# A change to a kernel

A Trainium2 kernel in raw Bass. Each change is traced through the code before it is run; then its result is given, and at the end why.

## The inputs

From the reference program:

~~~python
D_MODEL = 1024
BATCH = 1
SEQ = 256
DEPTH = 2
GRID_W = 64
HEAD_DIM = 64
N_HEADS_TOTAL = D_MODEL // HEAD_DIM
GROUP_HEADS = N_HEADS_TOTAL // 4
GROUP_KV_HEADS = GROUP_HEADS // 2
GQA_GROUP = GROUP_HEADS // GROUP_KV_HEADS
MIX_WIDTH = 4 * GROUP_HEADS * HEAD_DIM
ROPE_THETA = 10000.0
NORM_EPS = 1e-6
Q_BLOCK = 128
NEG_INF = -1e30
NA_WIN_ROWS = 8
NA_WIN_COLS = 16
MLA_Q_RANK = D_MODEL // 4
MLA_KV_RANK = D_MODEL // 8
MLA_NOPE = HEAD_DIM
MLA_ROPE = HEAD_DIM // 2
MLA_V = HEAD_DIM
SW_WINDOW = 128
D_FF = 2816
CONV_W = 3
SPLIT_SIZES = (
    GROUP_HEADS * HEAD_DIM, GROUP_HEADS * HEAD_DIM, GROUP_HEADS * HEAD_DIM,
    MLA_Q_RANK, MLA_KV_RANK, MLA_ROPE,
    GROUP_HEADS * HEAD_DIM, GROUP_KV_HEADS * HEAD_DIM, GROUP_KV_HEADS * HEAD_DIM,
    GROUP_HEADS * HEAD_DIM, GROUP_KV_HEADS * HEAD_DIM, GROUP_KV_HEADS * HEAD_DIM,
)
IN_COLS = sum(SPLIT_SIZES)
HEAD_DIM_2 = D_MODEL // 16
SB_HEADS = 6
ML_HEADS = 6
SG_GROUPS = 4
IN_WIDTH = sum(IN_SIZES)
def setup_inputs(seed=0):
    out = dict(first_inputs(seed))
    for name, value in second_inputs(seed + 1).items():
        if name != "x":
            out[name + "_2"] = value
    return out
def setup_inputs(seed=0):
    import zlib
    import numpy as np
    out = dict(_drawn_inputs(seed))
    spreads = {}
    factors = {'mla_q_gain': 2.866,
     'ax_q_gain': 3.139,
     'ax_k_gain': 3.065,
     'sw_sink': 8.0,
     'conv_b': 4.167,
     'norm1_g_2': 4.338,
     'sb_qn_g_2': 8.0,
     'sb_kn_g_2': 8.0,
     'ml_conv_b_2': 8.0,
     'ml_i_b_2': 64.0,
     'sg_vn_g_2': 8.0,
     'sg_b_2': 8.0,
     'out_g_2': 5.346,
     'norm2_g_2': 8.0}
    for name, (base, spread) in spreads.items():
        noise = np.random.default_rng([zlib.crc32(name.encode()), seed]).standard_normal(out[name].shape)
        drawn = base * np.exp(spread * noise) if base else spread * noise
        out[name] = jnp.asarray(drawn.astype(out[name].dtype))
    for name, factor in factors.items():
        out[name] = (out[name] * factor).astype(out[name].dtype)
    return out
~~~

## The kernel

This version passes the check below. Parts that the changes do not touch are left out, as marked.

~~~python
from collections import namedtuple
from contextlib import ExitStack
import numpy as np
import concourse.bass as bass
from concourse import mybir
F32 = mybir.dt.float32
F32R = mybir.dt.float32r
BF16 = mybir.dt.bfloat16
U32 = mybir.dt.uint32
ALU = mybir.AluOpType
ACT = mybir.ActivationFunctionType
AX = mybir.AxisListType.X
P = 128
T = 256
NT = T // P
D = 1024
KD = D // P
L = 2
HD = 64
# ... lines 20 to 28 left out
NF = FF // P
# ... lines 30 to 34 left out
PH = 8
TOPK = 16
NKEY = 128
def plan_of(sizes):
    plan, at = {}, 0
# ... lines 40 to 48 left out
def build(nc, a, out, dbg=None, blocks=(1, 2)):
    with ExitStack() as ctx:
# ... lines 51 to 57 left out
        ARENA_N = 45824
        HT_AT = ARENA_N
        arena_bytes = -(-nc.sbuf_base // 32) * 32
        ARENA = sb("ARENA", [P, ARENA_N + 2 * KD * T])
        part_tensors = {}
        bank = [ctx.enter_context(nc.psum_tensor(f"bank{i}", [P, 512], F32)) for i in range(8)]
# ... lines 64 to 70 stand in the diff
            if name not in semaphores:
                semaphores[name] = nc.alloc_semaphore(name, row_loaded[-1].num + 1 + len(semaphores))
                numbers_used.add(semaphores[name].num)
            return semaphores[name]
# ... lines 75 to 87 left out
        ident = const("ident")
        def arena(at, n, parts=P):
            assert at + n <= ARENA_N + 2 * KD * T, (at, n)
            return ARENA[0:parts, at:at + n]
        def shaped(at, *shape):
            n = int(np.prod(shape))
            ap = arena(at, n)
            strides = [int(np.prod(shape[i + 1:])) for i in range(len(shape))]
            return view(ap, *zip(strides, shape))
# ... lines 97 to 104 left out
        def mm3(out_ap, w_hi, w_lo, x_hi, x_lo, start, stop):
            mm = nc.tensor.matmul
# ... lines 107 to 133 left out
        def post_norm(turn, done, out_bank, gain, gain_sem, mg, junk):
# ... lines 135 to 137 left out
            def act(act):
                act.wait_ge(*done)
                for t in range(NT):
                    for n in range(2):
                        if n == 1:
                            act.wait_ge(S(tag + "_scaled"), before + 2 * t + 1)
                        nc.scalar.activation(junk[:, 2 * t + n, :], out_bank[t][n][:, :], ACT.Square, scale=D ** -0.5,
                                             accum_out=ss[:, 2 * t + n:2 * t + n + 1]).then_inc(S(tag + "_squares"), 1)
# ... lines 146 to 153 left out
            def dve(dve):
                dve.wait_ge(*done)
# ... lines 156 to 164 left out
                for t in range(NT):
                    dve.wait_ge(S(tag + "_rstd"), before_x + t + 1)
                    nc.vector.scalar_tensor_tensor(X[:, t, :], mg[:, t, :], rstd[:, t:t + 1], X[:, t, :],
                                                   ALU.mult, ALU.add).then_inc(S(tag + "_x"), 1)
# ... lines 169 to 175 left out
        def pre_norm(tag, x_ready, l, which, xn, banks_read=None, first=4, turn=0, late=False):
# ... lines 177 to 180 left out
            def act_squares(act):
                for t in range(NT):
                    if x_ready:
                        act.wait_ge(*x_ready(t))
                    nc.scalar.activation(xn[:, t, :], X[:, t, :], ACT.Square, scale=D ** -0.5,
                                         accum_out=ss[:, t:t + 1]).then_inc(S(tag + "_squares"), 1)
# ... lines 187 to 202 left out
            def dve_low(dve, k0=0, k1=KD):
                for k in range(k0, k1):
                    dve.wait_ge(S(tag + "_hi"), before_k + k + 1)
                    nc.vector.scalar_tensor_tensor(HT_LO[:, k, :], bank[(k + first) % 8][:, 0:T], gain(k), HT_HI[:, k, :],
                                                   ALU.mult, ALU.subtract).then_inc(S(tag + "_lo"), 1)
# ... lines 208 to 228 left out
        def ring_linear(tag, w_view, raw_at, unit_at, chunks, ring):
            n_units = KD * len(chunks)
            def unit(n):
# ... lines 232 to 245 left out
            def high(act, n):
# ... lines 247 to 251 left out
                nc.scalar.copy(unit(n)[0], raw(n)).then_inc(S(tag + "_hi"), 1)
            def low(dve, n):
                dve.wait_ge(S(tag + "_hi"), n + 1)
                nc.vector.tensor_tensor(unit(n)[1], raw(n), unit(n)[0], ALU.subtract).then_inc(S(tag + "_lo"), 1)
# ... lines 256 to 272 left out
        def gated_ffn(tag, l, at, x_low):
# ... lines 274 to 298 left out
            def sp_down_early(sp):
                for s in range(2):
                    load_down(sp, s, s)
                sp.dma_start(arena(conv_at, NF * 8), a["conv_params"][l, :, :]).then_inc(s_("conv_loaded"), 16)
            def sp_rest(sp):
                with sp.Fori(1, NF // 2) as it:
                    for s in range(2):
                        j = it * 2 + s
                        sp.wait_ge(s_("up_lo"), it * 8 + 4 * (s - 1))
                        load_up(sp, j, s)
                        sp.wait_ge(s_("down_lo"), it * 4 + 2 * (s - 1))
                        load_down(sp, j, s)
            def pe_early(pe):
                pe.sem_inc(s_("up_used"), 2)
                pe.sem_inc(s_("down_used"), 2)
            def pe(pe):
                def up(s, j, first=False):
                    pe.wait_ge(s_("ubank_free"), j)
                    for u in range(4):
                        pe.wait_ge(s_("up_lo"), j * 4 + (u - 3))
                        side, half = u // 2, u % 2
# ... lines 320 to 352 left out
            def act_split_up(act, s, j, turn):
                act.wait_ge(s_(f"up_loaded{s}"), turn)
                act.wait_ge(s_("up_used"), j)
                for u in range(4):
                    nc.scalar.copy(up_hi[s][u], up_raw[s][:, u, :]).then_inc(s_("up_hi"), 1)
            def act_split_down(act, s, j, turn):
                act.wait_ge(s_(f"down_loaded{s}"), turn)
                act.wait_ge(s_("down_used"), j)
                for n in range(2):
                    nc.scalar.copy(down_hi[s][n], down_raw[s][:, n, :]).then_inc(s_("down_hi"), 1)
            def act_early(act):
                act.sem_inc(s_("ubank_free"), 2)
# ... lines 365 to 367 left out
            def act(act, fill):
# ... lines 369 to 378 left out
                def gelu(s, j):
                    act.wait_ge(s_("conv_ready"), j)
                    nc.scalar.activation(ge[s], cc[s][:, 0, :], ACT.Gelu_apprx_tanh).then_inc(s_("gelu_ready"), 1)
# ... lines 382 to 410 left out
            def dve_split_down(dve, s, j):
                for n in range(2):
                    dve.wait_ge(s_("down_hi"), j * 2 + (n - 1))
                    nc.vector.tensor_tensor(down_lo[s][n], down_raw[s][:, n, :], down_hi[s][n],
                                            ALU.subtract).then_inc(s_("down_lo"), 1)
# ... lines 416 to 456 left out
            return stage(sp_up_early=sp_up_early, sp_down_early=sp_down_early, sp_rest=sp_rest, pe_early=pe_early, pe=pe, act_early=act_early, act=act,
                         dve_early=dve_early, dve=dve, out_bank=[[bank[2 * t + n] for n in range(2)] for t in range(NT)],
                         done=(s_("down_used"), NF + 2))
# ... lines 460 to 471 left out
        def first_layers():
# ... lines 473 to 501 left out
            xn = shaped(post_gain_at + 2 * D, NT, D)
# ... lines 503 to 527 left out
            def mixing(l):
# ... lines 529 to 598 left out
                def act(act):
# ... lines 600 to 608 left out
                    def lat_squares():
                        act.drain()
                        for t in range(NT):
                            nc.scalar.activation(junk, z[:, t, B_CQ:B_CQ + 256], ACT.Square, accum_out=ssB[:, t:t + 1])
                            act.drain()
                            last = nc.scalar.activation(junk[:, 0:128], z[:, t, B_CKV:B_CKV + 128], ACT.Square,
                                                        accum_out=ssB[:, 2 + t:3 + t])
# ... lines 616 to 641 left out
                    def exps(h):
# ... lines 643 to 698 left out
                def dve(dve):
# ... lines 700 to 751 left out
                    def scaled(h):
# ... lines 753 to 755 left out
                        if masked[h]:
# ... lines 757 to 760 left out
                            add = bias[:, i, :, :] if kind == "na" else const("mask_sw", (T, NT), (1, T))
# ... lines 762 to 771 left out
                    def normalised(h):
# ... lines 773 to 777 left out
                        nc.vector.reciprocal(sums[:, h, :], sums[:, h, :]).then_inc(s_("att_recip"), 1)
# ... lines 779 to 781 left out
                    def low_part(pair):
                        dve.wait_ge(s_("att_hi"), pair + 1)
                        nc.vector.tensor_tensor(HT_LO[:, pair, :], bank[4 + pair % 2][:, 0:T], HT_HI[:, pair, :],
                                                ALU.subtract).then_inc(s_("att_lo"), 1)
# ... lines 786 to 825 left out
                def pe(pe):
# ... lines 827 to 859 left out
                    def scores(h):
# ... lines 861 to 875 left out
                    def turn(h):
# ... lines 877 to 1064 left out
            return ring
        def second_layers(ring):
# ... lines 1067 to 1073 stand in the diff
            heads_at = region(HEADS_AT, *[6 * T] * 4, NT * 384, NT * NH6 * 65, T, 4)
            sb_hi, sb_lo, ml_hi, ml_lo = [view(parts(at, 6 * T), (T, 6), (1, T)) for at in heads_at[0:4]]
            sbv = shaped(heads_at[4], NT, 384)
            vaug = shaped(heads_at[5], NT, NH6, 65)
            m_row, m_rows = ARENA[0:NH6, heads_at[6]:heads_at[6] + T], arena(heads_at[6], T)
            sgb = arena(heads_at[7], 4)
            z_at, qkc_at, qkm_at, sq_at, svg_at, conv_at, ifb_at = region(WQ_AT, NT * Z2, 6 * T, 6 * T, NT * 768, 256, 32, 2)
# ... lines 1081 to 1085 left out
            xn = shaped(XN_AT, NT, D)
# ... lines 1087 to 1116 left out
            def mixing_in(l, ring):
# ... lines 1118 to 1130 left out
                def unit(n):
# ... lines 1132 to 1139 left out
                def high(act, n):
# ... lines 1141 to 1145 left out
                    nc.scalar.copy(unit(n)[0], raw(n)).then_inc(S("in2_hi"), 1)
                def low(dve, n):
                    dve.wait_ge(S("in2_hi"), n + 1)
                    nc.vector.tensor_tensor(unit(n)[1], raw(n), unit(n)[0], ALU.subtract).then_inc(S("in2_lo"), 1)
# ... lines 1150 to 1188 left out
                def sb_high(act, g):
                    act.wait_ge(S("sb_turned"), 6)
                    nc.scalar.copy(sb_hi[:, g, :], bank[4 + g % 3][:, g // 3 * T:(g // 3 + 1) * T]).then_inc(S("sb_high"), 1)
                def sb_low(dve, g):
                    dve.wait_ge(S("sb_high"), 6)
                    nc.vector.tensor_tensor(sb_lo[:, g, :], bank[4 + g % 3][:, g // 3 * T:(g // 3 + 1) * T], sb_hi[:, g, :],
                                            ALU.subtract).then_inc(S("sb_low"), 1)
                def act(act, attend):
                    for n in range(UNITS, n_units):
# ... lines 1198 to 1223 left out
                        if (c, k) == (8, 7):
                            act.wait_ge(S("m_ready"), 1)
                            nc.scalar.activation(row(6), row(6), ACT.Exp, scale=-1.0).then_inc(S("em_ready"), 1)
# ... lines 1227 to 1233 left out
                        if (c, k) == (9, 7):
                            act.wait_ge(S("ml_silu"), 1)
                            nc.scalar.copy(ml_hi, qkm).then_inc(S("ml_high"), 1)
# ... lines 1237 to 1242 left out
                def dve(dve, attend):
# ... lines 1244 to 1256 left out
                    for n in range(UNITS, n_units):
# ... lines 1258 to 1306 left out
                        if (c, k) == (8, 5):
                            dve.drain()
                            tt(row(6), row(4), row(5), ALU.add).then_inc(S("m_ready"), 1)
# ... lines 1310 to 1338 left out
                    tt(ml_lo, qkm, ml_hi, ALU.subtract).then_inc(S("ml_low"), 1)
# ... lines 1340 to 1422 left out
            NPICK = PH * TOPK
            units = [(t, h) for t in range(NT) for h in range(PH)]
# ... lines 1425 to 1431 stand in the diff
            groups = [(0, (0, 2, 4)), (0, (1, 3, 5)), (1, (0, 2)), (1, (1, 3)), (1, (4, 5))]
            N_GROUPS = len(groups)
# ... lines 1434 to 1445 left out
            row_banks = [(bank[0], bank[1]), (bank[2], bank[3])]
# ... lines 1447 to 1450 left out
            HT = [shaped(HT_AT + t * 2 * D, KD, P) for t in range(NT)]
            wq_at = [WQ_AT + h % 4 * 2 * D for h in range(PH)]
            wq_at[4:6] = [UNIT_AT + s * 2 * D for s in (2, 3)]
            gain_row = arena(HT_AT + D, D)
            keysT = shaped(KEYS_AT, PH, 2, NKEY)
            gate_at, picked_at, dots_at, gelu_at, diag_at = region(GATES_AT, T, T, T, T, 4 * P)
            gate = shaped(gate_at, NT, NPICK)
            picked = shaped(picked_at, NT, NPICK).bitcast(U32)
            dots = shaped(dots_at, NT, NPICK)
# ... lines 1460 to 1465 stand in the diff
                pair = lambda at: shaped(at, 2, TOPK)
                return stage(rest=shaped(rest, 2, NKEY), sv=pair(sv), siu=pair(siu).bitcast(U32), si=pair(si),
                             best=arena(best, T), rest2=arena(rest2, T), bv=arena(bv, TOPK), bpu=arena(bpu, TOPK).bitcast(U32),
                             ku=pair(ku).bitcast(U32), kf=pair(kf), idx=pair(idx), number=arena(number, TOPK),
                             eq=shaped(eq_at, 2, TOPK, TOPK))
            choices = [choice(XN_AT + D, HT_AT + 7 * 512), choice(WORK_AT, WORK_AT + 1008)]
            Q_AT = WORK_AT + 1792
            q_ring = [shaped(Q_AT + i * 2 * T, 2, NT, P) for i in range(2)]
            sc = [shaped(Q_AT + 4 * T + (h + PH - 1) % PH * 4 * NKEY, 2, NT, NKEY) for h in range(PH)]
# ... lines 1475 to 1480 stand in the diff
            step_after_row = {1: 2, 17: 3, 21: 4, 25: 5, 29: 6, 33: 7, 49: 8, 65: 9, 81: 10}
            ADD_ROW, SUM_ROW, NORM_ROW, TURN_ROW, TAKE_ROW = 4, 6, 9, 9, 13
            def mixing_out(l, ring, next_loads):
# ... lines 1484 to 1512 left out
                mm = nc.tensor.matmul
# ... lines 1514 to 1524 left out
                def softplus(dve, j):
                    dve.wait_ge(S("sb_log"), j + 1)
                    nc.vector.scalar_tensor_tensor(lg[j], zs[j], 0.0, lg[j], ALU.max, ALU.add).then_inc(S("sb_softplus"), 1)
                def sb_arg(dve, j):
# ... lines 1529 to 1531 left out
                    nc.vector.tensor_tensor(blocks(zs[j], j), sums, blocks(zs[j], j), ALU.subtract).then_inc(S("sb_arg"), 1)
# ... lines 1533 to 1543 left out
                def sb_weight(act, j):
                    act.wait_ge(S("sb_arg"), j + 1)
                    nc.scalar.activation(lg[j], zs[j], ACT.Exp, scale=-1.0).then_inc(S("sb_weight"), 1)
                def score(to, j, i, kb, hi, lo, part):
                    t, heads = groups[j]
                    h = heads[i]
                    side = slice((h % 2) * HD, (h % 2 + 1) * HD)
# ... lines 1551 to 1553 left out
                def two_scores(to, j, hi, lo, done):
# ... lines 1555 to 1560 left out
                    even.then_inc(S(done), 1)
                    odd.then_inc(S(done), 1)
                def last_scores(pe, to, hi, lo, done):
                    for i in range(2):
# ... lines 1565 to 1567 left out
                        if i == 0:
                            last.then_inc(S(done + "_even"), 1)
                            pe.wait_ge(S(done + "_even"), 1)
                    last.then_inc(S(done), 1)
# ... lines 1572 to 1645 left out
                def ml_weight(act, j):
                    t, heads = groups[j]
                    act.wait_ge(S("ml_rows"), j + 1)
                    for i, h in enumerate(heads):
                        for kb in range(t + 1):
                            last = nc.scalar.activation(block(mlw[j], j, i, kb), block(m_bank[j], j, i, kb), ACT.Exp,
                                                        scale=-1.0, bias=acol[:, kb, h:h + 1])
                    last.then_inc(S("ml_weight"), 1)
                def load_wq(sp, h):
                    sp.dma_start(shaped(wq_at[h], 2, D),
                                 a["wq_tiles"][l, 2 * h:2 * h + 2, :, :].rearrange("s p n -> p s n")
                                 ).then_inc(S(f"wq_loaded{h}"), 16)
                def loads_a_layer(i):
                    return 16 * slot_of.count(slot_of[i])
                def sp(sp):
                    sp.wait_ge(S("in2_used"), KD * len(in_chunks))
                    sp.wait_ge(S("sb_turned"), 6)
                    sp.wait_ge(S("uv_ready"), 1)
                    sp.wait_ge(S("cols_turned"), 1)
                    sp.wait_ge(S("ml_low"), 1)
                    load_wq(sp, 0)
                    sp.dma_start(gain_row, a["norm2_g_2"][l:l + 1, :].broadcast_to([P, D])
                                 ).then_inc(S("x_gain_loaded"), 16)
                    sp.dma_start(arena(KEYS_AT, NSET * NKEY), a["keys_t"][l, :, :]).then_inc(S("keys_loaded"), 16)
                    sp.dma_start(base, a["layer_base"][l, :, :]).then_inc(S("base_loaded"), 16)
                    load_wq(sp, 1)
                    for h in range(2, 6):
                        load_wq(sp, h)
                    for h in range(6, PH):
# ... lines 1675 to 1683 stand in the diff
                        pool.wait_ge(S("x_sums"), t + 1)
# ... lines 1685 to 1691 stand in the diff
                        if i == 6:
                            pool.wait_ge(S("out2_done"), 2 * NT - 1)
                        if i == 8:
                            pool.wait_ge(S("out2_done"), 2 * NT)
                        if i == 0:
                            pool.wait_ge(S("picked_ready"), 1)
                        elif i == 8:
                            pool.wait_ge(S("picked_ready"), 2)
                        elif i % TOPK == 0:
                            pool.wait_ge(S("picked_ready"), i // TOPK + 2)
                        if row_before[i] is None:
                            if i >= FEW:
                                pool.wait_ge(S("q_filled"), len(steps))
                        else:
                            pool.wait_ge(S("row_used"), row_before[i] + 1)
                        nc.gpsimd.indirect_dma_start(
                            out=slot[slot_of[i]], out_offset=None, in_=table[:, :],
                            in_offset=bass.IndirectOffsetOnAxis(ap=picked[:, t, c:c + 1], axis=0)
# ... lines 1710 to 1715 stand in the diff
                        for i, h in enumerate(heads):
                            for kb in range(t + 1):
                                last = mm(to[:, h * n:(h + 1) * n], block(w, j, i, kb), v(kb, h), start=(kb == 0),
# ... lines 1719 to 1765 left out
                    def queries(s):
# ... lines 1767 to 1774 left out
                        for side in range(2):
                            w = shaped(wq_at[h] + side * D, KD, P)
                            for k in range(KD):
                                if len(ts) == NT:
                                    to, x = q_bank[:, side * T:(side + 1) * T], view(HT[0][:, k, :], (2 * D, NT), (1, P))
                                    to = view(to, (P, NT), (1, P))
                                else:
                                    at = side * T + ts[0] * P
                                    to, x = q_bank[:, at:at + P], HT[ts[0]][:, k, :]
                                last = mm(to, w[:, k, :], x, start=(k == 0), stop=(k == KD - 1), skip_group_check=True)
                        last.then_inc(S("q_filled"), 1)
                    def key_scores(s):
# ... lines 1787 to 1789 left out
                        if s >= 1:
                            pe.wait_ge(S("sc_taken"), s)
                        for side in range(2):
                            for t in ts:
                                last = mm(key_bank[:, (2 * side + t) * P:(2 * side + t + 1) * P], q_ring[s % 2][:, side, t, :],
                                          keysT[:, h, side, :], start=True, stop=True, skip_group_check=True)
                        last.then_inc(S("sc_filled"), 1)
                    def add_row(i):
                        t, c = rows[i]
# ... lines 1799 to 1808 stand in the diff
                    ml_values(0)
                    ml_values(1)
# ... lines 1811 to 1833 left out
                    turn_y(1)
                    out(1, 0)
# ... lines 1836 to 1845 stand in the diff
                                rows_in_a_loop(i0, count)
                        if i in inside:
# ... lines 1848 to 1855 left out
                def act(act):
# ... lines 1857 to 1876 left out
                    def x_squares(t):
                        for c in range(2):
                            act.wait_ge(S("x_added"), 2 * t + c + 1)
                            cols = slice(c * 512, (c + 1) * 512)
                            nc.scalar.activation(xn[:, t, cols], X[:, t, cols], ACT.Square, scale=D ** -0.5,
                                                 accum_out=xss[:, 2 * t + c:2 * t + c + 1]).then_inc(S("x_squares"), 1)
# ... lines 1883 to 1895 left out
                    def take_scores(s):
# ... lines 1897 to 1902 left out
                        last.then_inc(S("sc_taken"), 1)
                    def gate_exp(u):
                        t, h = units[u]
                        g = gate[:, t, h * TOPK:(h + 1) * TOPK]
                        act.wait_ge(S("gate_arg"), u + 1)
                        nc.scalar.activation(g, g, ACT.Exp, accum_out=gate_sum[:, u:u + 1]).then_inc(S("gate_exp"), 1)
                    def gelu(i):
                        t, c = rows[i]
                        act.wait_ge(S("dots_ready"), i + 1)
# ... lines 1912 to 1933 left out
                    y_root(1)
                    take_queries(1)
# ... lines 1936 to 1942 stand in the diff
                        if i == ADD_ROW:
                            x_squares(1)
# ... lines 1945 to 1948 left out
                        if i - 7 in step_after_row:
                            take_scores(step_after_row[i - 7])
# ... lines 1951 to 1956 stand in the diff
                    def ml_probs(j):
                        dve.wait_ge(S("ml_weight"), j + 1)
                        dve.wait_ge(S("ml_scores"), j + 1)
                        stt(mlw[j], used(ml_bank[j], j), HD ** -0.5, mlw[j], ALU.mult, ALU.mult).then_inc(S("ml_probs"), 1)
                    def y_sums(t):
# ... lines 1962 to 1975 left out
                        v.tensor_scalar(ss, ss, 1.0 / HD, EPS, ALU.mult, ALU.add).then_inc(S("y_sums"), 1)
# ... lines 1977 to 1993 left out
                    def add_mixed(t):
                        for c in range(2):
                            dve.wait_ge(S("out2_done"), 2 * t + c + 1)
                            xx = X[:, t, c * 512:(c + 1) * 512]
                            tt(xx, xx, out_banks[t][c][:, :], ALU.add).then_inc(S("x_added"), 1)
                    def x_sum(t):
                        dve.wait_ge(S("x_squares"), 2 * t + 2)
                        v.tensor_scalar(xss[:, 2 * t:2 * t + 1], xss[:, 2 * t:2 * t + 1], xss[:, 2 * t + 1:2 * t + 2], EPS,
                                        ALU.add, ALU.add).then_inc(S("x_sums"), 1)
                    def normed(t):
# ... lines 2004 to 2006 left out
                        stt(xn[:, t, :], X[:, t, :], x_rstd[:, t:t + 1], gain_row, ALU.mult, ALU.mult
                            ).then_inc(S("x_xn"), 1)
                    def take_x(t):
                        dve.wait_ge(S("x_turned"), 2 * t + 2)
                        tt(HT[t][:, 4:8, :], view(out_banks[t][1][:, :], (P, 4), (1, P)),
# ... lines 2012 to 2025 stand in the diff
                        dve.drain()
                        for side in range(2):
                            v.max_index(w.siu[:, side, 8:16], w.sv[:, side, 8:16], w.rest[:, side, :])
                        v.tensor_tensor(view(w.best, (16, 16), (1, 16)), view(w.sv[:, 0, 0:1], (1, 16), (0, 16)),
# ... lines 2030 to 2036 stand in the diff
                        v.max_index(w.bpu[:, 0:8], w.bv[:, 0:8], w.best)
# ... lines 2038 to 2057 stand in the diff
                        dve.drain()
                        v.tensor_scalar(ku[:, 0, :], bpu, 4, None, ALU.logical_shift_right)
# ... lines 2060 to 2063 left out
                        v.tensor_tensor(eq, view(w.kf[:, 0, c0:c0 + 1], (TOPK, 2), (1, n), (0, TOPK)),
                                        const("iota", (0, 2), (0, n), (1, TOPK)), ALU.is_equal)
                        dve.drain()
                        v.tensor_tensor(eq, eq, view(w.si, (TOPK, 2), (0, n), (1, TOPK)), ALU.mult)
                        dve.drain()
                        v.reduce_sum(idx, eq, AX)
                        dve.drain()
# ... lines 2071 to 2078 stand in the diff
                        dve.wait_ge(S("gate_exp"), u + 1)
                        v.reciprocal(gate_sum[:, u:u + 1], gate_sum[:, u:u + 1])
# ... lines 2081 to 2090 stand in the diff
                        t, c = rows[i]
                        if i % TOPK == 0:
                            normalise(i // TOPK)
                        dve.wait_ge(S("gelu_ready"), i + 1)
                        if i >= N_DIAG:
# ... lines 2096 to 2103 stand in the diff
                    ml_probs(0)
                    ml_probs(1)
# ... lines 2106 to 2127 left out
                    y_sums(1)
                    y_scaled(1)
# ... lines 2130 to 2136 stand in the diff
                            numbers(1)
                        row_dots(i)
                        if i >= 1:
                            diagonal(i - 1)
# ... lines 2141 to 2148 left out
                        u = i // TOPK + AHEAD
                        if i % TOPK == 11 and u < len(units):
                            first_choice(u)
                        if i % TOPK == 15 and u < len(units):
# ... lines 2153 to 2161 stand in the diff
                             suffix_sums=suffix_sums, ml_rows=ml_rows, ml_scores=ml_scores, gates=gates, gated=gated,
                             ml_weight=ml_weight)
# ... lines 2164 to 2238 left out
    before = p[:, None] < p
# ... lines 2240 to 2255 left out
def lay_out(i):
# ... lines 2257 to 2264 left out
    for at in (1696, 1184):
# ... lines 2266 to 2277 left out
    rows = np.stack([window[:, :, 7 - q:11 - q] for q in range(4)], axis=2)
# ... lines 2279 to 2299 left out
def kernel(**inputs):
# ... lines 2301 to 2303 left out
    arrays, args = {}, {}
    for name, v in lay_out(inputs).items():
        arrays[f"in_{name}"] = v
        args[name] = nc.dram_tensor(f"in_{name}", v.shape, mybir.dt.from_np(v.dtype), kind="ExternalInput").ap()
# ... lines 2308 to 2311 left out
~~~

## The check

Each version is built for the chip and then run in the instruction-level simulator with its race detector on. The run must end, and the outputs must be finite and agree with the reference within bounds. A version can fail by a data race, a semaphore race, a deadlock, NaN or inf, wrong values, a read of memory that it has not written, or a refusal by the build. The simulator fills memory that was never written with NaN and refuses most reads of bytes that still belong to an earlier tile.

## Change 1, to the kernel above

~~~diff
--- before.py
+++ after.py
@@ -64,7 +64,7 @@
         SLOTS = 12
         PIECES, PIECE_N = 8, 2 * 512
         w_loaded = [nc.alloc_semaphore(f"w_loaded{q}") for q in range(PIECES)]
-        row_loaded = [nc.alloc_semaphore(f"row_loaded{s}") for s in range(SLOTS)]
+        row_loaded = [nc.alloc_semaphore(f"row_loaded{s}") for s in range(16)]
         semaphores = {}
         numbers_used = set()
         def S(name):
@@ -1067,7 +1067,9 @@
             HEADS_AT, WQ_AT, XN_AT, KEYS_AT, GATES_AT, WORK_AT = 16384, 24576, 32768, 34816, 36864, 38688
             SLOTS_AT = ([UNIT_AT + s * 2 * D for s in (0, 1)] + [HEADS_AT + s * 2 * D for s in range(4)]
                         + [RING_AT + s * 2 * D for s in range(4)] + [UNIT_AT + s * 2 * D for s in (2, 3)])
+            SLOTS_AT += [WQ_AT + s * 2 * D for s in range(4)]
             slot = [arena(at, 2 * D) for at in SLOTS_AT]
+            late_home = [12, 13, 14, 15, 6, 7, 8, 9, 10, 11, 0, 1, 2, 3, 4, 5]
             def region(at, *sizes):
                 starts = [at + sum(sizes[:i]) for i in range(len(sizes))]
                 return starts
@@ -1425,7 +1427,9 @@
             rows = [(t, h * TOPK + k) for t, h in units for k in range(TOPK)]
             AHEAD = 2
             FEW, N_FEW = 10, 110
-            slot_of = [i % FEW if i < N_FEW else (i - N_FEW) % SLOTS for i in range(len(rows))]
+            LATE = NPICK
+            slot_of = [i % FEW if i < N_FEW else (i - N_FEW) % SLOTS if i < LATE else late_home[i % TOPK]
+                       for i in range(len(rows))]
             in_slot = [slot_of[:i].count(slot_of[i]) for i in range(len(rows))]
             row_before = [max([j for j in range(i) if slot_of[j] == slot_of[i]], default=None) for i in range(len(rows))]
             table = a["uv_rows"]
@@ -1460,6 +1464,11 @@
             gelu_dots = shaped(gelu_at, NT, NPICK)
             N_DIAG = 4
             diag = [arena(diag_at + i * P, P) for i in range(N_DIAG)]
+            late_diag = [arena(HT_AT + r * P, P) for r in range(TOPK)]
+            late_dots, late_gelu = dots[:, 1, 0:TOPK], gelu_dots[:, 1, 0:TOPK]
+            gate_raw, gate_now = gate[:, 1, 0:TOPK], gate[:, 1, TOPK:2 * TOPK]
+            picked_next = picked[:, 1, TOPK:2 * TOPK]
+            picked_now = [picked[:, 1, (2 + p) * TOPK:(3 + p) * TOPK] for p in range(2)]
             def choice(at, eq_at):
                 (rest, sv, siu, si, best, rest2, bv, bpu, ku, kf, idx,
                  number) = region(at, 2 * NKEY, 2 * TOPK, 2 * TOPK, 2 * TOPK, T, T, TOPK, TOPK, 2 * TOPK, 2 * TOPK, 2 * TOPK, TOPK)
@@ -1475,6 +1484,10 @@
             base_at, gate_sum_at = region(EXTRA_AT + NCONST2 + P, 16, len(units))
             base = arena(base_at, 1)
             gate_sum = arena(gate_sum_at, len(units))
+            late_sc = shaped(Q_AT + 4 * T + 4 * NKEY, 6, 2, NT, NKEY)
+            scores_now = shaped(HT_AT + TOPK * P, 2, NKEY)
+            first_late = LATE // TOPK
+            n_late = len(units) - first_late
             steps = ([(h, (0,)) for h in range(3)] + [(3, (0, 1))] + [(h, (1,)) for h in range(3)]
                      + [(h, (0, 1)) for h in range(4, PH)])
             step_of = {(t, h): i for i, (h, ts) in enumerate(steps) for t in ts}
@@ -1675,9 +1688,9 @@
                         sp.wait_ge(S("q_filled"), step_of[1, h - 4] + 1)
                         load_wq(sp, h)
                     if next_loads:
-                        sp.wait_ge(S("row_used"), 250)
+                        sp.wait_ge(S("row_used"), LATE + 10)
                         next_loads(sp, 0, PIECES // 2)
-                        sp.wait_ge(S("row_used"), 252)
+                        sp.wait_ge(S("row_used"), LATE + 12)
                         next_loads(sp, PIECES // 2, PIECES)
                 def pool(pool):
                     def x_root(t):
@@ -1685,7 +1698,7 @@
                         nc.gpsimd.tensor_tensor(x_rstd[:, t:t + 1], xss[:, 2 * t:2 * t + 1], HALF[:, 0:1], ALU.pow
                                                 ).then_inc(S("x_rstd"), 1)
                     x_root(0)
-                    for i, (t, c) in enumerate(rows):
+                    for i, (t, c) in enumerate(rows[:LATE + TOPK]):
                         if i == 2:
                             pool.wait_ge(S("sb_values"), N_GROUPS)
                             pool.wait_ge(S("ml_values"), N_GROUPS)
@@ -1710,6 +1723,23 @@
                         ).then_inc(row_loaded[slot_of[i]], 16)
                         if i == SLOTS + SUM_ROW - 3:
                             x_root(1)
+                    def late_rows(unit):
+                        now = picked_now[unit % 2]
+                        pool.wait_ge(S("late_numbers"), 1)
+                        pool.sem_inc(S("late_numbers"), -1)
+                        nc.gpsimd.tensor_copy(now, picked_next)
+                        pool.drain()
+                        for r in range(TOPK):
+                            pool.wait_ge(S("slot_free"), 1)
+                            pool.sem_inc(S("slot_free"), -1)
+                            nc.gpsimd.indirect_dma_start(
+                                out=slot[late_home[r]], out_offset=None, in_=table[:, :],
+                                in_offset=bass.IndirectOffsetOnAxis(ap=now[:, r:r + 1], axis=0)
+                            ).then_inc(row_loaded[late_home[r]], 16)
+                    with pool.Fori(0, (len(units) - first_late - 2) // 2):
+                        late_rows(first_late + 1)
+                        late_rows(first_late + 2)
+                    late_rows(len(units) - 1)
                 def pe(pe):
                     def values(to, n, j, w, v):
                         t, heads = groups[j]
@@ -1799,10 +1829,10 @@
                         pe.wait_ge(S("diagonals_waiting"), 1)
                         nc.tensor.sem_inc(S("diagonals_waiting"), -1)
                         for n in range(2):
-                            last = mm(row_banks[t][n][:, :], diag[i % N_DIAG],
+                            last = mm(row_banks[t][n][:, :], diag[i % N_DIAG] if i < LATE else late_diag[i % TOPK],
                                       slot[slot_of[i]][:, D + n * 512:D + (n + 1) * 512],
                                       start=(c == 0), stop=(c == NPICK - 1), skip_group_check=True)
-                        last.then_inc(S("row_used"), 1)
+                        last.then_inc(S("slot_free") if LATE <= i < len(rows) - TOPK else S("row_used"), 1)
                     sb_scores(pe, 2)
                     sb_values(0)
                     sb_values(1)
@@ -1836,10 +1866,10 @@
                     out(1, 1)
                     def rows_in_a_loop(i0, count):
                         with nc.tensor.Fori(0, count):
-                            for i in range(i0, i0 + SLOTS):
+                            for i in range(i0, i0 + TOPK):
                                 add_row(i)
-                    looped = [(132, 10)]
-                    inside = [i for i0, count in looped for i in range(i0, i0 + count * SLOTS)]
+                    looped = [(LATE + TOPK, len(units) - first_late - 2)]
+                    inside = [i for i0, count in looped for i in range(i0, i0 + count * TOPK)]
                     for i in range(len(rows)):
                         for i0, count in looped:
                             if i == i0:
@@ -1936,7 +1966,18 @@
                     take_scores(1)
                     take_y(1)
                     gate_exp(0)
-                    for i in range(len(rows)):
+                    def late_gelus(done, args=None, scores=None):
+                        for r in range(TOPK):
+                            act.wait_ge(S("dots_ready"), done + (r + 1))
+                            nc.scalar.activation(late_gelu[:, r:r + 1], late_dots[:, r:r + 1], ACT.Gelu_apprx_tanh
+                                                 ).then_inc(S("late_gelu"), 1)
+                            if r == 4 and args is not None:
+                                act.wait_ge(S("gate_arg"), args)
+                                nc.scalar.activation(gate_raw, gate_raw, ACT.Exp,
+                                                     accum_out=gate_sum[:, first_late:first_late + 1]).then_inc(S("gate_exp"), 1)
+                            if r == 9 and scores is not None:
+                                nc.scalar.copy(scores_now, scores).then_inc(S("scores_now"), 1)
+                    for i in range(LATE):
                         gelu(i)
                         if i == 3:
                             gate_exp(1)
@@ -1951,6 +1992,10 @@
                         u = i // TOPK + 1
                         if i % TOPK == 1 and AHEAD <= u < len(units):
                             gate_exp(u)
+                    with act.Fori(0, n_late - 2) as it:
+                        late_gelus(it * TOPK + LATE, it + (first_late + 2), late_sc[:, it, :, 1, :])
+                    late_gelus(LATE + TOPK * (n_late - 2), len(units))
+                    late_gelus(LATE + TOPK * (n_late - 1))
                 def dve(dve):
                     v = nc.vector
                     tt, stt = v.tensor_tensor, v.scalar_tensor_tensor
@@ -2012,14 +2057,15 @@
                            view(x_gain(4), (1, 4), (0, P)), ALU.mult).then_inc(S("ht_dve"), 1)
                     def first_choice(u):
                         t, h = units[u]
-                        w = choices[u >= AHEAD]
                         dve.wait_ge(S("sc_taken"), step_of[t, h] + 1)
+                        first_choice_of(choices[u >= AHEAD], [sc[h][:, side, t, :] for side in range(2)])
+                    def first_choice_of(w, scores):
                         for side in range(2):
-                            v.max(w.sv[:, side, 0:8], sc[h][:, side, t, :])
+                            v.max(w.sv[:, side, 0:8], scores[side])
                         dve.drain()
                         for side in range(2):
-                            v.max_index(w.siu[:, side, 0:8], w.sv[:, side, 0:8], sc[h][:, side, t, :])
-                            v.match_replace(w.rest[:, side, :], w.sv[:, side, 0:8], sc[h][:, side, t, :], -3e38)
+                            v.max_index(w.siu[:, side, 0:8], w.sv[:, side, 0:8], scores[side])
+                            v.match_replace(w.rest[:, side, :], w.sv[:, side, 0:8], scores[side], -3e38)
                         dve.drain()
                         for side in range(2):
                             v.max(w.sv[:, side, 8:16], w.rest[:, side, :])
@@ -2030,7 +2076,8 @@
                                         view(w.sv[:, 1, 0:1], (0, 16), (1, 16)), ALU.add)
                         dve.drain()
                     def best_eight(u):
-                        w = choices[u >= AHEAD]
+                        best_eight_of(choices[u >= AHEAD])
+                    def best_eight_of(w):
                         v.max(w.bv[:, 0:8], w.best)
                         v.tensor_copy(view(w.si, (1, 2 * TOPK)), view(w.siu, (1, 2 * TOPK)))
                         dve.drain()
@@ -2038,20 +2085,25 @@
                     def next_eight(u):
                         t, h = units[u]
                         w = choices[u >= AHEAD]
+                        next_eight_of(w)
+                        if u <= first_late:
+                            gate_args(w, gate[:, t, h * TOPK:(h + 1) * TOPK])
+                        dve.drain()
+                    def next_eight_of(w):
                         v.match_replace(w.rest2, w.bv[:, 0:8], w.best, -3e38)
                         dve.drain()
                         v.max(w.bv[:, 8:16], w.rest2)
                         dve.drain()
                         v.max_index(w.bpu[:, 8:16], w.bv[:, 8:16], w.rest2)
-                        v.tensor_scalar(gate[:, t, h * TOPK:(h + 1) * TOPK], w.bv, w.bv[:, 0:1], None, ALU.subtract
-                                        ).then_inc(S("gate_arg"), 1)
-                        dve.drain()
+                    def gate_args(w, to):
+                        v.tensor_scalar(to, w.bv, w.bv[:, 0:1], None, ALU.subtract).then_inc(S("gate_arg"), 1)
                     def second_choice(u):
                         best_eight(u)
                         next_eight(u)
                     def numbers(u, c0=0, n=TOPK):
                         t, h = units[u]
-                        w = choices[u >= AHEAD]
+                        numbers_of(choices[u >= AHEAD], picked[:, t, h * TOPK + c0:h * TOPK + c0 + n], c0, n)
+                    def numbers_of(w, to, c0=0, n=TOPK, done="picked_ready"):
                         ku, kf, idx = [view(x[:, 0, c0:c0 + 1], (TOPK, 2), (1, n)) for x in (w.ku, w.kf, w.idx)]
                         bpu, number = w.bpu[:, c0:c0 + n], w.number[:, c0:c0 + n]
                         eq = view(w.eq[:, 0, 0:1, 0:1], (n * TOPK, 2), (TOPK, n), (1, TOPK))
@@ -2071,8 +2123,7 @@
                         v.scalar_tensor_tensor(number, idx[:, 0, :], float(NKEY), idx[:, 1, :], ALU.mult, ALU.add)
                         dve.wait_ge(S("base_loaded"), 16)
                         dve.drain()
-                        v.tensor_scalar(picked[:, t, h * TOPK + c0:h * TOPK + c0 + n], number, base, None, ALU.add
-                                        ).then_inc(S("picked_ready"), 1)
+                        v.tensor_scalar(to, number, base, None, ALU.add).then_inc(S(done), 1)
                     def normalise(u):
                         t, h = units[u]
                         g = gate[:, t, h * TOPK:(h + 1) * TOPK]
@@ -2081,10 +2132,12 @@
                         dve.drain()
                         v.tensor_scalar(g, g, gate_sum[:, u:u + 1], None, ALU.mult)
                         dve.drain()
+                    def loaded_by(i):
+                        return l * loads_a_layer(i) + 16 * (in_slot[i] + 1)
                     def row_dots(i):
                         t, c = rows[i]
                         u = slot[slot_of[i]][:, 0:D]
-                        dve.wait_ge(row_loaded[slot_of[i]], l * loads_a_layer(i) + 16 * (in_slot[i] + 1))
+                        dve.wait_ge(row_loaded[slot_of[i]], loaded_by(i))
                         v.tensor_tensor_reduce(u, u, xn[:, t, :], 1.0, 0.0, ALU.mult, ALU.add, dots[:, t, c:c + 1]
                                                ).then_inc(S("dots_ready"), 1)
                     def diagonal(i):
@@ -2096,8 +2149,39 @@
                             dve.wait_ge(S("row_used"), i - N_DIAG + 1)
                         v.tensor_scalar(diag[i % N_DIAG], ident, gelu_dots[:, t, c:c + 1], gate[:, t, c:c + 1],
                                         ALU.mult, ALU.mult).then_inc(S("diagonals_waiting"), 1)
+                    def late_unit(turn, choose=True, numbered=True):
+                        w = choices[1]
+                        for r in range(TOPK):
+                            u = slot[late_home[r]][:, 0:D]
+                            dve.wait_ge(row_loaded[late_home[r]], turn * 16 + loaded_by(LATE + r))
+                            v.tensor_tensor_reduce(u, u, xn[:, 1, :], 1.0, 0.0, ALU.mult, ALU.add, late_dots[:, r:r + 1]
+                                                   ).then_inc(S("dots_ready"), 1)
+                            if r == 0:
+                                dve.wait_ge(S("gate_exp"), turn + (first_late + 1))
+                                v.reciprocal(gate_sum[:, first_late:first_late + 1], gate_sum[:, first_late:first_late + 1])
+                                dve.drain()
+                                v.tensor_scalar(gate_now, gate_raw, gate_sum[:, first_late:first_late + 1], None, ALU.mult)
+                                dve.drain()
+                            else:
+                                late_diagonal(r - 1)
+                            if r == 3 and numbered:
+                                gate_args(w, gate_raw)
+                                numbers_of(w, picked_next, done="late_numbers")
+                            if r == 11 and choose:
+                                dve.wait_ge(S("scores_now"), 1)
+                                dve.sem_inc(S("scores_now"), -1)
+                                first_choice_of(w, [scores_now[:, side, :] for side in range(2)])
+                            if r == 15 and choose:
+                                best_eight_of(w)
+                                next_eight_of(w)
+                        late_diagonal(TOPK - 1)
+                        dve.sem_inc(S("late_gelu"), -TOPK)
+                    def late_diagonal(r):
+                        dve.wait_ge(S("late_gelu"), r + 1)
+                        v.tensor_scalar(late_diag[r], ident, late_gelu[:, r:r + 1], gate_now[:, r:r + 1],
+                                        ALU.mult, ALU.mult).then_inc(S("diagonals_waiting"), 1)
                     def add_out(t):
-                        dve.wait_ge(S("row_used"), (t + 1) * NPICK)
+                        dve.wait_ge(S("row_used"), (LATE, LATE + TOPK)[t])
                         for n in range(2):
                             xx = X[:, t, n * 512:(n + 1) * 512]
                             v.tensor_tensor(xx, xx, row_banks[t][n][:, :], ALU.add)
@@ -2130,7 +2214,7 @@
                     take_y(1)
                     next_eight(0)
                     numbers(0, 8, 8)
-                    for i in range(len(rows)):
+                    for i in range(LATE):
                         if i == 4:
                             first_choice(1)
                             second_choice(1)
@@ -2153,9 +2237,13 @@
                             second_choice(u)
                         if i % TOPK == 3 and AHEAD <= u - 1 < len(units):
                             numbers(u - 1)
-                        if i == NPICK + 4:
-                            add_out(0)
-                    diagonal(len(rows) - 1)
+                    diagonal(LATE - 1)
+                    dve.wait_ge(S("sc_taken"), len(steps))
+                    with dve.Fori(0, n_late - 2) as it:
+                        late_unit(it)
+                    late_unit(n_late - 2, choose=False)
+                    add_out(0)
+                    late_unit(n_late - 1, choose=False, numbered=False)
                     add_out(NT - 1)
                 return stage(load_out=load_out, sp=sp, pool=pool, pe=pe, act=act, dve=dve, scaled=scaled, softplus=softplus,
                              sb_arg=sb_arg, magnitudes=magnitudes, logs=logs, sb_weight=sb_weight, sb_scores=sb_scores,
~~~

### Trace

**Step 1. The hunks.**
- `row_loaded` grows from 12 to 16 semaphores.
- `SLOTS_AT` gains slots 12..15 at `WQ_AT`. `late_home` orders all 16 slots.
- `LATE = NPICK` = 128. Rows 128..255 use `late_home[i % 16]`.
- `late_diag` (HT_AT+0..2047), `late_dots`, `late_gelu`, `gate_raw`, `gate_now`, `picked_next`, `picked_now`, `late_sc`, `scores_now` (HT_AT+2048..2303) are new.
- SP waits on `row_used` at 138 and 140.
- Pool issues rows 0..143 unrolled, then `late_rows` for units 9..15.
- PE uses `late_diag` and `slot_free`; its loop becomes rows 144..239.
- ACT and DVE run rows 0..127 unrolled, then loops over 6 units and two tails. `add_out` thresholds become 128 and 144.
- The choice helpers are split.

**Step 2. Sizes.** There are 16 units, `first_late` = 8 and `n_late` = 8. The loops run turns 0..5 (units 8..13), then turns 6 and 7. Pool's `Fori(0, 3)` covers six units (9..14) and then unit 15. PE runs 6 trips of 16 rows, 144..239, then 240..255 unrolled. All four engines see 128 late rows.

**Step 3. Do slots 12..15 collide with `wq`?** They cover words 24576..32767, where `wq_at` puts h = 0..3, 6 and 7. Rows 128..131 have `row_before` None and i >= FEW, so `pool.wait_ge(S("q_filled"), len(steps))` precedes them. Slots 10 and 11 (h = 4, 5) are first used at rows 120 and 121 under the same wait. Row 132 takes slot 6, last used by row 116, and waits for 117. Row 143 takes slot 5, last used by row 127, and waits for 128. PE gives exactly 128 `row_used` before row 128, so this neither hangs nor overlaps.

**Step 4. `slot_free`.** PE increments for 128 <= i < 240, which is 112 times. Pool consumes 7 × 16 = 112. The k-th increment comes from a matmul on `late_home[k % 16]`, and Pool's k-th gather targets that slot. Matmuls complete in program order, so a wait for 1 followed by a decrement identifies the right slot. The in-place write of `u` by the dot product precedes its diagonal, hence that matmul.

**Step 5. `row_loaded` values.** Each late turn loads each slot once. `turn * 16 + loaded_by(LATE + r)` takes the first late count and adds 16 per turn. Slot 0: 11 loads below row 110, then rows 110 and 122, so row 138 is the 14th and waits for 224; turn 7 waits for 336 = 21 × 16, which equals `loads_a_layer`. Layer 1 starts from there. Two late gathers of one slot are never in flight together, since the second needs `slot_free`.

**Step 6. Numbers.** `numbers(8)` runs at i = 115 and brings `picked_ready` to 10, which is what row 128 waits for (8 + 2). Unit 9 is chosen at i = 123 and 127. Turn 0, r = 3 writes `picked_next` for unit 9. `late_numbers` rises 7 times (turns 0..6) and is consumed 7 times. Can DVE overwrite `picked_next` while Pool copies it? Turn 1 reaches r = 3 only after waiting for unit 9 rows, issued after the copy and `pool.drain()`. Can `picked_now` be overwritten under a gather? Unit 11's copy needs the signal from turn 2, which follows waits for all of unit 9's rows. The parities 1, 0, ..., 1 alternate through unit 15. The drain also covers the hazard between Q7 cores named in the GPSIMD Engine Reference. The values are far below 2^24, so even a copy through fp32 would stay exact.

**Step 7. Gates.** `gate_arg` reaches 9 in the unrolled part (units 0..8, since `next_eight(9)` skips it). Trip `it` of ACT waits for it + 10, met by DVE's r = 3 of that turn: 10 at turn 0, 15 at turn 5. The tail waits for 16, met by turn 6. `gate_exp` is 9 before the loop, because i = 113 does u = 8; DVE waits for turn + 9, up to 16 at turn 7, and ACT supplies 9 + 7. `gate_raw` is read into `gate_now` at r = 0, with a drain, before r = 3 overwrites it. `gate_sum[:, 8:9]` is refilled only after that. Units 8's initial exp writes precisely these bytes.

**Step 8. Does ACT's wait at r == 4 close a cycle?** ACT needs `gate_arg` from r = 3. DVE at r = 3 first runs `late_diagonal(2)`, needing gelu 3, already issued. DVE's r = 4 diagonal needs gelu 4, also earlier on ACT. No cycle. At r == 9 the score copy waits for nothing from DVE beyond `dots_ready`, and DVE asks at r = 11.

**Step 9. Scores.** `sc[h]` sits in cell (h + 7) % 8, so h = 2 is cell 1. `late_sc` begins at cell 1, hence index `it` is h = it + 2. Unit it + 10 is t = 1, h = it + 2, matching `late_sc[:, it, :, 1, :]`. Turn 5 selects unit 15, the last. ACT overwrites `scores_now` only after the next turn's tenth dot, which is behind DVE's drained `first_choice_of`. The decrement to 0 precedes that dot too.

**Step 10. HT bytes.** `late_diag` covers HT[0] and `gain_row`; `scores_now` covers part of HT[1]. PE reads HT in `queries`. DVE has `dve.wait_ge(S("sc_taken"), len(steps))` before the loop. ACT took the last scores near row 88, after PE's last key scores, which depend on the last queries. `choices[0]` has its eq at HT_AT+3584, clear of both; `choices[1]` ends at WORK_AT+1520, below Q_AT. Every byte read is written first.

**Step 11. Is `late_diag[r]` reused too early?** It is written in turn + 1 after that turn's wait on `row_loaded[late_home[r]]`, whose gather needed `slot_free` from the matmul that read it. Sixteen buffers and this chain suffice. `late_dots[r]` is rewritten after `late_diagonal(r)` waited for its gelu. `late_gelu[r]` is rewritten after a later dot of the in-order DVE.

**Step 12. The `late_gelu` count.** It rises to 16 per turn. ACT's next increment needs a dot issued after `dve.sem_inc(S("late_gelu"), -TOPK)`, so turns never mix. ACT's `dots_ready` targets run 129..224, then 225..240 and 241..256, matching DVE's counts.

**Step 13. DVE neighbours.** `next_eight_of` ends without a drain after `max_index`. Its `bpu` is read at the next turn's r = 3, after the two drains of r = 0. `gate_args` reads `bv` after the same drains. `first_choice_of` ends with a drain before r = 15.

**Step 14. PE loop and accumulation.** Rows 144..159 have c = 16..31, so start and stop are False on every trip. Row 128 starts banks 2 and 3, row 255 stops them. `add_out(0)` needs 128, reached after the last t = 0 row; it reads banks 0 and 1 while PE writes 2 and 3. `add_out(1)` needs 128 + 16 = 144.

**Step 15. SP.** `row_used` 138 means the last unit's r = 0..9 are done: slots 12..15 and 6..11. The pieces, four of 1024 words then four more, fit ring slots 6..9, as the earlier 250 and 252 thresholds imply. No later row uses the ring. The bodies of `next_loads` and the layer boundary are left out, as is the total of semaphores (eight more now).

**Step 16. Weighing.** No fault was found. The riskiest new access is the write of `late_diag` over HT and its reuse each turn; the `sc_taken` wait and the `slot_free` to `row_loaded` chain close it. The residual risk lies in unseen layer-boundary code, the semaphore total and the dynamic index into `late_sc`. The forecast is a pass.

Verdict before the run: it passes the check (chance of passing: 80 in 100).

### Result

The version passed the check. It also gave the right result on a Trainium2 chip.

## Why change 1 passed

A near version failed with a semaphore race:

~~~text
SemaphoreRace: Pool (I-11898) drains, which waits for semaphore $156 late_loaded0 to reach 144, the software DGE's count for the DMAs it queued on it, but the semaphore is at 16 after being decremented or cleared without a dma_reset: on hardware Pool is still waiting (dma_reset the semaphore before clearing it).
~~~

From that version to this one (the hunks that bear on the fault; 2 others are left out):

~~~diff
--- before.py
+++ after.py
@@ -65,5 +65,5 @@
         PIECES, PIECE_N = 8, 2 * 512
         w_loaded = [nc.alloc_semaphore(f"w_loaded{q}") for q in range(PIECES)]
-        row_loaded = [nc.alloc_semaphore(f"row_loaded{s}") for s in range(SLOTS)]
+        row_loaded = [nc.alloc_semaphore(f"row_loaded{s}") for s in range(16)]
         semaphores = {}
         numbers_used = set()
@@ -1669,5 +1670,5 @@
                                  ).then_inc(S(f"wq_loaded{h}"), 16)
                 def loads_a_layer(i):
-                    return 16 * slot_of[:LATE].count(slot_of[i])
+                    return 16 * slot_of.count(slot_of[i])
                 def sp(sp):
                     sp.wait_ge(S("in2_used"), KD * len(in_chunks))
@@ -1720,5 +1721,5 @@
                             out=slot[slot_of[i]], out_offset=None, in_=table[:, :],
                             in_offset=bass.IndirectOffsetOnAxis(ap=picked[:, t, c:c + 1], axis=0)
-                        ).then_inc(row_loaded[slot_of[i]] if i < LATE else S(f"late_loaded{i % TOPK}"), 16)
+                        ).then_inc(row_loaded[slot_of[i]], 16)
                         if i == SLOTS + SUM_ROW - 3:
                             x_root(1)
@@ -1735,5 +1736,5 @@
                                 out=slot[late_home[r]], out_offset=None, in_=table[:, :],
                                 in_offset=bass.IndirectOffsetOnAxis(ap=now[:, r:r + 1], axis=0)
-                            ).then_inc(S(f"late_loaded{r}"), 16)
+                            ).then_inc(row_loaded[late_home[r]], 16)
                     with pool.Fori(0, (len(units) - first_late - 2) // 2):
                         late_rows(first_late + 1)
@@ -2133,8 +2133,10 @@
                         v.tensor_scalar(g, g, gate_sum[:, u:u + 1], None, ALU.mult)
                         dve.drain()
+                    def loaded_by(i):
+                        return l * loads_a_layer(i) + 16 * (in_slot[i] + 1)
                     def row_dots(i):
                         t, c = rows[i]
                         u = slot[slot_of[i]][:, 0:D]
-                        dve.wait_ge(row_loaded[slot_of[i]], l * loads_a_layer(i) + 16 * (in_slot[i] + 1))
+                        dve.wait_ge(row_loaded[slot_of[i]], loaded_by(i))
                         v.tensor_tensor_reduce(u, u, xn[:, t, :], 1.0, 0.0, ALU.mult, ALU.add, dots[:, t, c:c + 1]
                                                ).then_inc(S("dots_ready"), 1)
@@ -2148,13 +2150,13 @@
                         v.tensor_scalar(diag[i % N_DIAG], ident, gelu_dots[:, t, c:c + 1], gate[:, t, c:c + 1],
                                         ALU.mult, ALU.mult).then_inc(S("diagonals_waiting"), 1)
-                    def late_unit(loads, exps, choose=True, numbered=True):
+                    def late_unit(turn, choose=True, numbered=True):
                         w = choices[1]
                         for r in range(TOPK):
                             u = slot[late_home[r]][:, 0:D]
-                            dve.wait_ge(S(f"late_loaded{r}"), loads)
+                            dve.wait_ge(row_loaded[late_home[r]], turn * 16 + loaded_by(LATE + r))
                             v.tensor_tensor_reduce(u, u, xn[:, 1, :], 1.0, 0.0, ALU.mult, ALU.add, late_dots[:, r:r + 1]
                                                    ).then_inc(S("dots_ready"), 1)
                             if r == 0:
-                                dve.wait_ge(S("gate_exp"), exps)
+                                dve.wait_ge(S("gate_exp"), turn + (first_late + 1))
                                 v.reciprocal(gate_sum[:, first_late:first_late + 1], gate_sum[:, first_late:first_late + 1])
                                 dve.drain()
@@ -2238,10 +2240,9 @@
                     diagonal(LATE - 1)
                     dve.wait_ge(S("sc_taken"), len(steps))
-                    n_late = len(units) - first_late
                     with dve.Fori(0, n_late - 2) as it:
-                        late_unit(it * 16 + 16, it + (first_late + 1))
-                    late_unit(16 * (n_late - 1), len(units) - 1, choose=False)
+                        late_unit(it)
+                    late_unit(n_late - 2, choose=False)
                     add_out(0)
-                    late_unit(16 * n_late, len(units), choose=False, numbered=False)
+                    late_unit(n_late - 1, choose=False, numbered=False)
                     add_out(NT - 1)
                 return stage(load_out=load_out, sp=sp, pool=pool, pe=pe, act=act, dve=dve, scaled=scaled, softplus=softplus,
~~~

The easiest place to break is the count of the software-queued gathers in the new Pool loop. `late_rows` contains `pool.drain()`, and by the message a Pool drain waits for the software DGE's count for the DMAs it queued on a semaphore, so that semaphore must not be lowered between uses without a `dma_reset` while a later Pool drain follows. This rule comes from the message.

The near version counted late rows on `S(f"late_loaded{i % TOPK}")`, with waits `it * 16 + 16` that restart every layer. Each such semaphore gets 8 loads, 128, per layer. 144 is the ninth load, so the drain is likely the one in the second layer's first `late_rows`, after row 128's gather. The value 16 means that the first 128 had been taken away. The clearing lines are left out.

Here both gather sites use `.then_inc(row_loaded[late_home[r]], 16)` or `row_loaded[slot_of[i]]`, kept outside `semaphores` and, as the waits need, never lowered. `loaded_by` returns `l * loads_a_layer(i) + 16 * (in_slot[i] + 1)`, and `loads_a_layer` now counts all of `slot_of`. Slot 0 has 13 early and 8 late loads: row 138 waits for 224, turn 7 for 336 = 21 × 16, and the next layer goes on from 336. The semaphores that the change does lower, `slot_free`, `late_numbers`, `scores_now` and `late_gelu`, carry no DMA.

The trace in hindsight. The forecast was right. Step 5 decided it: 14th load at 224, 336 at turn 7, and layer 1 continuing from there. It did not ask what `pool.drain()` demands of a DMA semaphore, which is the near version's fault; the cumulative count it verified closes that too. Recounted: 112 `slot_free`, 7 `late_numbers`, `gate_exp` 9 then 16, `dots_ready` 129 to 256, eight added semaphores. Step 6's "far below 2^24" rests on the unprinted `layer_base` values; step 15 rests on left-out `next_loads` and layer-boundary lines. The result settles those, the semaphore total and the dynamic index into `late_sc`.

To carry over. When Pool gathers in a kernel with layers or loops are moved to another semaphore, check that nothing lowers it between uses without a `dma_reset` while a later Pool drain follows. If it is never lowered, recount each wait as earlier layers' loads plus this layer's.
